# A change to a kernel

A Trainium2 kernel in raw Bass. Each change is traced through the code before it is run; then its result is given, and at the end why.

## The inputs

From the reference program:

~~~python
D_MODEL = 1024
BATCH = 1
SEQ = 512
DEPTH = 1
N_META = 16
D_MIX = 2 * D_MODEL
D_SSD = D_MIX // 2
SSD_HEAD_DIM = 64
SSD_HEADS = D_SSD // SSD_HEAD_DIM
SSD_GROUPS = 2
SSD_HEADS_PER_GROUP = SSD_HEADS // SSD_GROUPS
SSD_STATE = 128
SSD_CONV = 4
SSD_CHUNK = 256
D_XBC = D_SSD + 2 * SSD_GROUPS * SSD_STATE
D_S5 = D_MIX - D_SSD
S5_GROUP_WIDTH = 16
S5_GROUPS = D_S5 // S5_GROUP_WIDTH
S5_STATE = 64
D_FF = 4 * D_MODEL
D_IN_PROJ = D_SSD + D_XBC + SSD_HEADS + D_S5
NORM_EPS = 1e-5
DT_MIN = 0.001
DT_MAX = 0.1
_first_inputs = first_inputs
_narrow_inputs = first_inputs
DEPTH_2 = 2
CTX_LEN = 256
GRID_W = 64
CONV_DIM = 512
CONV_K = 31
NA_HEADS = 8
HEAD_DIM = 64
NA_DIM = NA_HEADS * HEAD_DIM
NA_KH_MAX = 8
NA_KW = 16
ROPE_THETA = 10000.0
FFN_DIM = 2816
FFN_CONV_K = 3
N_BRANCH = 2
EPS = 1e-6
GLU_END = 2 * CONV_DIM
QKV_END = GLU_END + 3 * NA_DIM
IN_DIM = QKV_END + N_BRANCH * D_MODEL
_drawn_inputs = setup_inputs
def setup_inputs(seed=0):
    out = dict(first_inputs(seed))
    for name, value in second_inputs(seed + 1).items():
        if name != "x":
            out[name + "_2"] = value
    return out
def setup_inputs(seed=0):
    import zlib
    import numpy as np
    out = dict(_drawn_inputs(seed))
    spreads = {}
    factors = {'lam_re': 6.675,
     'ctx_2': 2.748,
     'norm1_g_2': 8.0,
     'conv_dw_b_2': 8.0,
     'conv_ln_g_2': 8.0,
     'conv_ln_b_2': 8.0,
     'na_rpb_2': 8.0,
     'norm2_g_2': 6.392,
     'ffn_dw_b_2': 6.896,
     'final_norm_g_2': 2.837}
    for name, (base, spread) in spreads.items():
        noise = np.random.default_rng([zlib.crc32(name.encode()), seed]).standard_normal(out[name].shape)
        drawn = base * np.exp(spread * noise) if base else spread * noise
        out[name] = jnp.asarray(drawn.astype(out[name].dtype))
    for name, factor in factors.items():
        out[name] = (out[name] * factor).astype(out[name].dtype)
    return out
~~~

## The kernel

This version passes the check below. Parts that the changes do not touch are left out, as marked.

~~~python
import itertools
import math
import numpy as np
import concourse.bass as bass
import concourse.mybir as mybir
from concourse.alu_op_type import AluOpType as ALU
F32 = mybir.dt.float32
F32R = mybir.dt.float32r
ACT = mybir.ActivationFunctionType
AX = mybir.AxisListType
P = 128
DM = 1024
NT = DM // P
SEQ, N_META = 512, 16
TM = SEQ + N_META
HALF = TM // 2
# ... lines 17 to 19 left out
NCH = 5
FRONT = NCH * CHUNK - TM
S5_G, S5_H, S5_P = 64, 16, 64
LB = 8
NB = TM // LB
# ... lines 25 to 41 left out
R = 4
# ... lines 43 to 59 left out
def vec_layout():
    at = 0
    for name, n in ([("g_mix", 8), ("cw0", 12), ("cw1", 12), ("cw2", 12), ("cw3", 12), ("cb", 12),
                     ("dtb", 1), ("alog", 1), ("dskip", 8), ("g_ssd", 8), ("b_glu", 16), ("g_s5", 8),
                     ("g_mlp", 8), ("g_final", 8), ("gf2", 8), ("c", 16), ("eps5", 1), ("eps6", 1), ("halfpi", 1), ("one", 1)]
# ... lines 65 to 70 left out
NVEC = vec_layout()
CONST = {"ident": 0, "ones": 128, "ones512": 256, "tri": 384, "rot": 512, "cos": 640, "sin": 1152, "keep": 1664}
NCONST = 1664 + NCH * CHUNK
class Steps:
    def __init__(self, sem, names, first=0):
        self.sem, self.names, self.n = sem, names, len(names)
# ... lines 77 to 83 left out
    def past(self, step, i=0, back=0):
        return (i + (self.first + CREDIT - back)) * self.n + self.names.index(step) + 1
def build(nc, A, out, ud, yd, pd):
# ... lines 87 to 104 left out
    XB = NT * TM * 4
    xhi = at("xhi", [P, NT, TM], O_X, F32R)
    xlo = at("xlo", [P, NT, TM], O_X + XB, F32R)
# ... lines 108 to 117 left out
    O_V = O_C + NCONST * 4
    vec = at("vec", [P, NVEC], O_V)
# ... lines 120 to 128 left out
    ps = nc.alloc_psum_tensor("ps", [P, 8, 512], F32)
# ... lines 130 to 136 left out
    keep = cst[0:16, CONST["keep"]:CONST["keep"] + NCH * CHUNK]
    def col(name, k=0):
        return vec[:, bass.ds(VEC[name][0] + k, 1)]
    def colr(name, n, k=0):
        return vec[:, VEC[name][0] + k:VEC[name][0] + k + n]
# ... lines 142 to 149 left out
    s_cst = sem("const_landed")
# ... lines 151 to 172 left out
    def acc(s, T):
        return ps[:, 2 * s, 0:T] if T <= 512 else ps[:, 2 * s:2 * s + 2, 0:HALF]
    def flat(ap, T):
        return ap if T <= 512 else ap.rearrange("p (a b) -> p a b", a=2)
    def split_hi(act, g, i=0, rb=0):
        if g >= N_UNITS or whole(g):
            return
        s, rnd = slot(g, i, rb)
        act.wait_ge(landed[s], (raw_round(g, i, rb) + 1) * 16)
        act.wait_ge(unit_done[s], rnd + 1)
        act.activation(whi[:, s], wraw[:, s], ACT.Copy).then_inc(hi_done[s], 1)
# ... lines 184 to 194 left out
    def act_units(act, U, n, per=4):
        def body(i):
            for j in range(per):
                split_hi(act, U + j + R, i, per // R)
        loop(act, min(n, (N_UNITS - R - U) // per), body)
    def parts_of(s, T, wide):
        if not wide:
            return [(s, 0, T)]
        return [(2 * s, 0, T)] if T <= 512 else [(2 * s, 0, HALF), (2 * s + 1, HALF, TM)]
# ... lines 204 to 209 left out
    def pe_unit(pe, g, i, rb, xh, xl, T, nk=8, dual=False, wide=False, c0=0, more=None, half=None):
# ... lines 211 to 227 left out
        for kt in range(nk):
# ... lines 229 to 233 left out
        for kt in range(nk):
# ... lines 235 to 238 left out
    def pe_quad(pe, g, i, rb, xh, xl, T, nk=8, hi=None, lo=None, wide=False, c0=0, more=None, between=None, held=None, early=None):
        tail = nk - 2
        def product(j, w, x, kt, start=False, stop=False):
# ... lines 242 to 247 left out
        if whole(g):
# ... lines 249 to 256 left out
            if between:
                between()
# ... lines 259 to 268 left out
        for kt in range(tail):
# ... lines 270 to 294 left out
        if between:
            between()
# ... lines 297 to 313 left out
    NS = SA + 32 * K
    nsq = at("nsq", [P, 2, TM], NS)
    nacc = at("nacc", [P, TM], NS + 8 * TM)
    nrs = at("nrs", [P, TM], NS + 12 * TM)
    ntt = at("ntt", [P, 2, TM], NS + 16 * TM)
    nst = at("nst", [P, 2, 5], NS + 24 * TM)
    n_sq, n_acc, n_sum, n_root, n_rec, n_row, n_t, n_hi, n_lo, n_fin = (
        steps("norm_square", "sq"), steps("norm_squares_added", "acc"), steps("norm_sum", "sum"),
        steps("norm_root", "root"), steps("norm_reciprocal", "rec"), steps("norm_row", "row"),
        steps("norm_scaled", "t"), steps("norm_hi", "hi"),
# ... lines 324 to 333 left out
    def norm_add(dve, n, kt, T):
        a = nacc[:, 0:T]
        dve.wait_ge(n_sq.sem, n_sq.past("sq", squares(n) + kt))
        if kt == 0:
            if n:
                dve.wait_ge(n_sum.sem, n_sum.past("sum", n - 1))
            dve.tensor_copy(a, nsq[:, 0, 0:T]).then_inc(n_acc.sem, 1)
# ... lines 341 to 356 stand in the diff
        act.wait_ge(n_sum.sem, n_sum.past("sum", n))
        tail = T % P
        if sums is None:
            ins = act.activation(nst[:, 0, 0:R], ps[:, R:2 * R, 0:1].rearrange("p a b -> p (a b)"), ACT.Sqrt, bias=col(eps))
        elif T > P:
            ins = act.activation(nst[:, 0, 0:T // P], ps[:, sums, 0:T // P], ACT.Sqrt, bias=col(eps))
        if tail:
            ins = act.activation(nst[0:tail, 0, T // P:T // P + 1], ps[0:tail, 6, T // P:T // P + 1], ACT.Sqrt, bias=col(eps)[0:tail])
        ins.then_inc(n_root.sem, 1)
    def scaled_tile(n, kt, T):
        return ps[:, 4 + kt % 2, 0:T] if n in (NORM["l0a"], NORM["l1a"], NORM["l1b"]) else ntt[:, kt % 2, 0:T]
    def norm_hi_act(act, n, kt, T, shift=None, dst=None, one=False):
        act.wait_ge(n_t.sem, n_t.past("t", t_before[n] + kt))
        b = shift(kt) if shift else 0.0
        act.activation((x1 if one else (dst or halves(T))[0])[:, kt, 0:T], scaled_tile(n, kt, T), ACT.Identity, bias=b).then_inc(n_hi.sem, 1)
    def raw_hi_act(act, n, kt, src, g, dst):
        act.activation(dst[:, kt, 0:SEQ], src(kt), ACT.Copy, scale=g(kt)).then_inc(n_hi.sem, 1)
    def raw_row_dve(dve, n):
        r = norm_row_dve(dve, n, SEQ)
        dve.tensor_copy(nrs[:, 0:SEQ], r)
        dve.drain()
        return nrs[:, 0:SEQ]
# ... lines 379 to 381 left out
    def keep_busy(pe, bank, n):
        for _ in range(n):
            pe.matmul(ps[:, bank, 0:2 * P], ident, cst[:, 0:2 * P], start=True, stop=True)
# ... lines 385 to 395 left out
    def norm_sums_pe(pe, n, T, bank=6):
# ... lines 397 to 400 left out
    def norm_rows_pe(pe, n, T):
        pe.wait_ge(n_rec.sem, n_rec.past("rec", n))
        for j, w in token_tiles(T):
            for lo, hi in [(j * P, j * P + w)] if T <= 512 or j != 2 else [(256, 264), (264, 384)]:
                bank, at0 = (7, 0) if T <= 512 else (6, 0) if lo < HALF else (7, HALF)
                last = pe.matmul(ps[:, bank, lo - at0:hi - at0], nst[0:w, 1, j:j + 1].to_broadcast([w, P]),
                                 ident[0:w, lo - j * P:hi - j * P], start=True, stop=True)
        last.then_inc(n_row.sem, 1)
    def norm_dve(dve, n, src, T, gain, split=True, shift=None, dst=None, one=False):
        norm_rec_dve(dve, n, T)
        if split:
            norm_scale_dve(dve, n, src, T, gain, shift, dst, one)
# ... lines 413 to 419 stand in the diff
        if tail:
# ... lines 421 to 431 stand in the diff
            dve.scalar_tensor_tensor(src(kt), src(kt), gain(kt), r, ALU.mult, ALU.mult).then_inc(n_fin.sem, 1)
        dve.drain()
    def norm_scale_dve(dve, n, src, T, gain, shift=None, dst=None, one=False, also=None):
        r = norm_row_dve(dve, n, T)
        yhi, ylo = dst or halves(T)
# ... lines 437 to 443 stand in the diff
                dve.drain()
                scaled(kt + 1)
            dve.wait_ge(n_hi.sem, n_hi.past("hi", h0 + kt))
            if not one:
                b = shift(kt) if shift else 0.0
                dve.scalar_tensor_tensor(ylo[:, kt, 0:T], t(kt), b, yhi[:, kt, 0:T].bitcast(F32),
                                         ALU.add, ALU.subtract).then_inc(n_lo.sem, 1)
# ... lines 451 to 453 left out
    NORM = {"mix": 0, "ssd": 1, "s5": 2, "mlp": 3, "c0a": 4, "final1": 5, "l0a": 6, "c0b": 7, "l0b": 8,
# ... lines 455 to 470 left out
    xin = at("xin", [P, NT, TM], O_HH)
    cin = at("cin", [P, 2, 3 + TM + 1], O_HH)
    cac = at("cac", [P, 2, TM], O_HH + 8 * (TM + 4))
    zs = at("zs", [P, NT, SEQ], O_HL)
    xbc = at("xbc", [P, XBC_TILES, NCH * CHUNK], SC + 4 * NT * TM)
    ad = at("ad", [16, 2, NCH * CHUNK], TB)
    sp1 = at("sp1", [16, 2], TB + 6144)
    adt = at("adt", [P, NCH, 2, 16], TB + 6208)
    nad = at("nad", [P, NCH, 16], TB + 6848)
    dte = at("dte", [P, NCH, 16], TB + 7168)
    dca = at("dca", [P, NCH, 16], TB + 7488)
    dtx = at("dtx", [16, TM], O_H)
    dty = at("dty", [16, TM], O_H + 2112)
# ... lines 484 to 489 left out
    def proj_pe(pe):
        loop_u = lambda base, n, T, c0=0: loop(pe, n, lambda i: [
            pe_unit(pe, base + j, i, 1, xhi, xlo, T, wide=True, c0=c0) for j in range(4)])
        pe_quad(pe, U_U, 0, 0, xhi, xlo, TM, wide=True, **normed("mix"))
        loop_u(U_U + R, 1, TM)
        pe_unit(pe, U_DT, 0, 0, xhi, xlo, TM, wide=True)
        loop_u(U_XBC, 3, TM)
        loop_u(U_Z, 2, SEQ, N_META)
    def proj_act(act):
        for m in range(NT):
# ... lines 500 to 503 left out
            act.activation(uk[:, m % 2].rearrange("p k (a c) -> p a c k", a=2),
                           ps[:, 2 * s:2 * s + 2, 0:HALF].rearrange("p a (c k) -> p a c k", k=LB), ACT.Copy).then_inc(acc_free[s], 1)
            split_hi(act, U_U + m + R)
# ... lines 507 to 510 left out
        act.activation(flat(dtx[:, :], TM), ps[0:16, 2 * s:2 * s + 2, 0:HALF], ACT.Identity, bias=col("dtb")[0:16]).then_inc(acc_free[s], 1)
        act.activation(sp1[:, 0:1], col("alog")[0:16], ACT.Exp).then_inc(s_dta.sem, 1)
        split_hi(act, U_DT + R)
# ... lines 514 to 521 left out
        for m in range(XBC_TILES):
# ... lines 523 to 525 left out
            act.activation(flat(cin[:, m % 2, 3:3 + TM], TM), acc(s, TM), ACT.Copy)
            act.wait_ge(s_xbc.sem, s_xbc.past("x", m, 2))
            act.activation(flat(cac[:, m % 2], TM), acc(s, TM), ACT.Identity, scale=col("cw3", m), bias=col("cb", m)).then_inc(acc_free[s], 1)
            split_hi(act, U_XBC + m + R)
# ... lines 530 to 532 left out
        for m in range(NT):
# ... lines 534 to 536 left out
            if m < R:
                split_hi(act, U_Z + m + R)
    def proj_dve(dve):
# ... lines 540 to 556 left out
        for m in range(XBC_TILES):
# ... lines 558 to 560 left out
            for k in range(3):
                ins = dve.scalar_tensor_tensor(o, cin[:, j % 2, k:k + TM], col(f"cw{k}", m), o, ALU.mult, ALU.add)
# ... lines 563 to 571 left out
    f_c, f_r = steps("ada_turned", "cols"), steps("ada_scalar", "rows", "ada")
# ... lines 573 to 584 left out
    def ada_rows(act, a):
        act.wait_ge(ada_used, 16 * a + 16)
        act.wait_ge(f_c.sem, f_c.past("cols", a, 1))
        for part in range(4):
            h = slice(32 * part, 32 * part + 2)
            ins = act.activation(ar[h], ps[h, 3, :], ACT.Copy)
# ... lines 591 to 593 left out
    def ada_cols(act, a):
        act.wait_ge(f_c.sem, f_c.past("cols", a))
        cols = ps[:, turned_bank(a), 0:32].rearrange("p (j a c) -> p a j c", j=4, a=4)
        act.activation(mod[:, :].rearrange("p l m c -> p (l m c)")[:, 32 * a:32 * a + 32].rearrange("p (a j c) -> p a j c", a=4, j=4),
                       cols, ACT.Copy).then_inc(f_r.sem, 1)
    def ada_turn(pe, a):
        pe.wait_ge(f_r.sem, f_r.past("rows", a))
        pe.wait_ge(f_r.sem, f_r.past("ada", a, 1))
# ... lines 602 to 606 left out
    def ada_dve(dve):
        dve.wait_ge(f_r.sem, f_r.past("ada", N_ADA // 16 - 1))
# ... lines 609 to 633 left out
    d_min, d_yv, d_xe, d_cb, d_wm, d_sv = (steps("ssd_clamped", "min"), steps("ssd_y_read", "yv"), steps("ssd_x_to_end", "xe"),
                                           steps("ssd_cb_masked", "cb"), steps("ssd_weights", "wm"), steps("ssd_state", "sv"))
# ... lines 636 to 646 left out
    def ssd_prologue_pe(pe):
        all_freed(pe, U_OUT1)
        pe.wait_ge(s_dtd.sem, s_dtd.past("dt"))
        for c in range(NCH):
# ... lines 651 to 655 left out
    def ssd_turn_pe(pe, c):
# ... lines 657 to 663 left out
        for g in range(2):
            if c < NCH - 1:
# ... lines 666 to 677 left out
    def ssd_y_pe(pe, c, g):
        i = 2 * (c - 1) + g
        pe.wait_ge(d_wm.sem, d_wm.past("wm", i))
# ... lines 681 to 694 left out
    def ssd_sums_pe(pe, c):
        pe.wait_ge(d_sq.sem, d_sq.past("sq", c - 1))
        for kt in range(NT):
            last = pe.matmul(ps[:, 4, c - 1:c], xbc[:, kt, chunk(c)], ones[:, 0:1], start=kt == 0, stop=kt == NT - 1)
        if c == NCH - 1:
            last.then_inc(n_sum.sem, 1)
    def ssd_pe(pe):
        ssd_prologue_pe(pe)
        ssd_turn_pe(pe, 0)
        for c in range(1, NCH):
            a = 16 * (c - 1)
            ada = lambda b, e: ada_pe(pe, a + b, a + e) if c < NCH - 1 else None
            ssd_rows_pe(pe, c, 0)
            ssd_rows_pe(pe, c, 1)
            if c > 1:
                ada_turn(pe, c - 2)
                ssd_y_pe(pe, c - 1, 0)
                pe.wait_ge(f_r.sem, f_r.past("ada", c - 2))
# ... lines 713 to 715 left out
            ada(0, 2)
            ssd_rows_pe(pe, c, 2)
            ada(2, 4)
            if c > 1:
                ssd_y_pe(pe, c - 1, 1)
            ssd_rows_pe(pe, c, 3)
            ada(4, 8)
# ... lines 723 to 732 stand in the diff
        i = 4 * (c - 1) + q
        act.wait_ge(d_min.sem, d_min.past("min", i))
        act.wait_ge(d_ce.sem, d_ce.past("ce", 2 * (c - 1) + q // 2, 2))
        act.activation(eb[:, heads_of(q)], ps[:, 4 + q % 2].rearrange("p (h l) -> p h l", h=4), ACT.Exp).then_inc(d_eb.sem, 1)
    def ssd_decay_act(act, c, g):
        act.wait_ge(d_min.sem, d_min.past("min", 4 * (c - 1) + 2 * g + 1))
        for h in range(8 * g, 8 * g + 8):
            last = act.activation(wd[:, c % 2, h], wd[:, c % 2, h], ACT.Exp, bias=nad[:, c, h:h + 1])
        last.then_inc(d_w.sem, 1)
    def ssd_keep_act(act, c):
# ... lines 743 to 745 left out
        act.activation(btok[:, :], ps[:, 2, 0:256].rearrange("p (a b) -> p a b", a=2), ACT.Copy).then_inc(d_bt.sem, 1)
    def ssd_state_act(act, c):
        act.wait_ge(d_sv.sem, d_sv.past("sv", c - 1))
        act.wait_ge(d_y.sem, d_y.past("y", 2 * (c - 1) - 1))
        for h in range(16):
            last = act.activation(st[:, (c + 1) % 2, h], st[:, c % 2, h], ACT.Copy, scale=dca[:, c, h:h + 1])
        last.then_inc(d_sd.sem, 1)
    def ssd_square_act(act, c):
        if c < NCH - 1:
# ... lines 755 to 758 left out
    def ssd_act(act):
        act.wait_ge(d_scal.sem, d_scal.past("scal"))
        act.activation(dte[:, :], dte[:, :], ACT.Exp)
        act.activation(dca[:, :], ps[:, 3, 256:256 + 16 * NCH].rearrange("p (c h) -> p c h", c=NCH), ACT.Exp).then_inc(d_exps.sem, 1)
        ssd_keep_act(act, 0)
        for c in range(1, NCH):
# ... lines 765 to 770 left out
            if c < NCH - 1:
                ssd_keep_act(act, c)
                ssd_state_act(act, c)
            if c < NCH - 1:
# ... lines 775 to 777 left out
            if c == NCH - 1:
                act.wait_ge(ada_used, ADA_SSD)
                for g in range(U_OUT1, U_OUT1 + R):
                    split_hi(act, g)
        for kt in range(NT):
            act.wait_ge(d_gd.sem, d_gd.past("g", 1))
            raw_hi_act(act, NORM["ssd"], kt, ysrc, g1("g_ssd"), hhi)
        ssd_square_act(act, NCH - 1)
    def ssd_pool(pool):
        def gate(c):
            pool.wait_ge(d_yv.sem, d_yv.past("yv", 2 * (c - 1) + 1))
            y = Y[:, :, chunk(c - 1)]
            pool.tensor_tensor(y, y, zs[:, :, chunk(c - 1)], ALU.mult).then_inc(d_gp.sem, 1)
        all_freed(pool, U_OUT1)
        for c in range(1, NCH):
            for g in range(2):
                i = 2 * (c - 1) + g
                pool.wait_ge(d_eb.sem, d_eb.past("eb", 4 * (c - 1) + 2 * g + 1))
# ... lines 796 to 801 stand in the diff
                pool.wait_ge(ada_used, ADA_SSD)
                for g in range(U_OUT1, U_OUT1 + R):
                    split_lo(pool, g)
            if c == 2:
                pool.wait_ge(d_ph, 1)
                for k in range(PHASES_DVE, 4):
                    s5_phases(pool, k)
# ... lines 809 to 818 left out
    def ssd_x_dve(dve, c):
# ... lines 820 to 827 left out
        if c < NCH - 1:
# ... lines 829 to 841 left out
    def ssd_dve(dve):
# ... lines 843 to 847 left out
        dve.tensor_copy(adt[:, :], ps[:, 3, 64:64 + 32 * NCH].rearrange("p (c k h) -> p c k h", c=NCH, k=2))
        dve.drain()
        dve.tensor_tensor(dte[:, :], ps[:, 3, 256:256 + 16 * NCH].rearrange("p (c h) -> p c h", c=NCH), adt[:, :, 0], ALU.subtract)
        dve.tensor_scalar(nad[:, :], adt[:, :, 0], -1.0, None, ALU.mult).then_inc(d_scal.sem, 1)
        for c in range(1, NCH):
# ... lines 853 to 865 left out
            for g in range(2):
                dve.wait_ge(d_w.sem, d_w.past("w", 2 * (c - 1) + g))
                w = wd[:, c % 2, group(g)]
                dve.tensor_tensor(w, w, cbm[:, g].unsqueeze(1).to_broadcast([P, 8, CHUNK]), ALU.mult).then_inc(d_wm.sem, 1)
            if c < NCH - 1:
                ssd_state_dve(dve, c)
        c = NCH - 1
# ... lines 873 to 879 left out
        for kt in range(NT):
            raw_lo_dve(dve, NORM["ssd"], kt, ysrc, g1("g_ssd"), hhi, hlo)
    ysrc = lambda kt: Y[:, kt]
    def add_pe(pe, U, n, xh, xl, T, nk=8, hi=None, lo=None, more=None):
        pe_quad(pe, U, 0, 0, xh, xl, T, nk, hi=hi, lo=lo, more=more)
        loop(pe, n - 1, lambda i: [pe_unit(pe, U + R + j, i, 1, xh, xl, T, nk, more=more) for j in range(4)])
    def add_unit_dve(dve, g, i, rb, m, dst, T, gate=None, other=None, r=None):
# ... lines 887 to 891 left out
        d = dst[:, m, 0:T]
# ... lines 893 to 900 left out
    def add_dve(dve, U, n, dst, T, gate=None, other=None):
        loop(dve, n, lambda i: [add_unit_dve(dve, U + j, i, 1, i * 4 + j, dst, T, gate, other) for j in range(4)])
        dve.drain()
    def add_norm_dve(dve, U, n, dst, T, gate=None):
        for m in range(NT):
            add_unit_dve(dve, U + m, 0, 0, m, dst, T, gate)
# ... lines 907 to 910 left out
    def add_norm_act(act, U, n, src, T):
        added = lambda e, kt: e.wait_ge(acc_free[(U + kt) % R], read_out(U + kt))
        root_ahead(act)
        for m in range(NT):
            split_hi(act, U + m + R)
# ... lines 916 to 967 left out
    f_tab, f_v, f_l = steps("s5_tables", "tab"), steps("s5_scan", "rot", "sp"), steps("s5_lo", "lo")
# ... lines 969 to 1061 left out
    def s5_phases(eng, c):
# ... lines 1063 to 1071 left out
        elif c == 3:
            ins.then_inc(d_pp, 1)
    def s5_load(sp, i):
        if i >= 3:
            sp.wait_ge(f_y.sem, f_y.past("y", i - 3))
        for k in range(LB):
            sp.dma_start(u3[i % 3][16 * k:16 * k + 16], ud[i].rearrange("(g h) (k c) -> k h g c", g=8, k=LB)[k]).then_inc(s_u3[i % 3], 16)
# ... lines 1079 to 1153 left out
    def s5_bat_pe(pe, i):
        pe.wait_ge(f_tab.sem, f_tab.past("tab", i))
        pe.wait_ge(f_r.sem, f_r.past("ada", max([a for k, a in ADA_END.items() if k <= i - 3], default=2)))
# ... lines 1157 to 1190 left out
    def s5_y_pe(pe, i, between):
        n = NBW - 1
        pe.wait_ge(f_v.sem, f_v.past("sp", i))
# ... lines 1194 to 1203 left out
        between()
# ... lines 1205 to 1235 left out
    def s5_bat_act(act, i):
        b = head_bank(i)
        act.wait_ge(f_hd.sem, f_hd.past("bat", i))
        for r in range(2):
            act.activation(dec[:, i % 2, r, :, 1:], s5m8[:, 4 * i:4 * i + 4].unsqueeze(2).to_broadcast([P, 4, NBW - 1]), ACT.Copy)
        act.activation(bat[:, :], ps[:, b:b + 2].rearrange("p r (q m) -> p r q m", q=4), ACT.Copy).then_inc(f_a.sem, 1)
    def s5_kernel_act(act, i):
# ... lines 1243 to 1247 left out
        if i:
            act.activation(k[:, 0], ps[0:16, b + 2].rearrange("p (q m) -> p q m", q=4), ACT.Copy)
            ins = act.activation(k[:, 1].rearrange("p (a q) m -> p a q m", a=2),
                                 ps[0:16, 6:8, 256:512].rearrange("p a (q m) -> p a q m", q=2), ACT.Copy)
        else:
            ins = act.activation(k, ps[0:16, b + 2:b + 4].rearrange("p g (q m) -> p g q m", q=4), ACT.Copy)
# ... lines 1254 to 1259 left out
    def s5_hi(act, i):
        act.wait_ge(s_yr[i], 16)
        act.activation(hhi[:, i], yf[:, i % 2], ACT.Copy).then_inc(f_h.sem, 1)
# ... lines 1263 to 1268 left out
    def s5_act(act):
# ... lines 1270 to 1274 left out
        for i in range(NT):
            if i == NT - 1:
                split_hi(act, U_GLU + 2)
# ... lines 1278 to 1290 left out
            elif i == NT - 1:
                split_hi(act, U_GLU + R - 1)
            if i:
                s5_hi(act, i - 1)
            if i == NT - 2:
                for g in range(U_GLU, U_GLU + 2):
                    split_hi(act, g)
# ... lines 1298 to 1300 left out
    def glu_hi_pe(pe, kt):
        if kt == 1:
            pe.wait_ge(f_r.sem, f_r.past("ada", N_ADA // 16 - 1))
        pe.wait_ge(f_h.sem, f_h.past("hi", kt))
    def glu_act(act):
# ... lines 1306 to 1308 left out
        src = lambda kt: s5o[:, kt]
        for m in range(NT):
            g = U_GLU + 2 * m
            split_hi(act, g + R)
# ... lines 1313 to 1316 left out
            split_hi(act, g + 1 + R)
# ... lines 1318 to 1324 left out
        norm_root_act(act, n, SEQ, "eps5")
    def glu_dve(dve):
        n, src = NORM["s5"], lambda kt: s5o[:, kt]
# ... lines 1328 to 1342 left out
    def out2_act(act):
        n = NORM["mlp"]
        added = lambda e, kt: e.wait_ge(acc_free[(U_OUT2 + kt) % R], read_out(U_OUT2 + kt))
        for m in range(NT):
            split_hi(act, U_OUT2 + m + R)
# ... lines 1348 to 1351 left out
        for kt in range(NT):
# ... lines 1353 to 1355 left out
        norm_root_act(act, n, SEQ, "eps5")
# ... lines 1357 to 1364 left out
        for kt in range(NT):
# ... lines 1366 to 1368 left out
    def raw_pe(pe, U, n, xh, xl, sums, late=None):
        pe_quad(pe, U, 0, 0, xh, xl, SEQ, early=sums, between=lambda: norm_rows_pe(pe, NORM[n], SEQ), **normed(n))
# ... lines 1371 to 1377 left out
    def raw_sums_ssd(pe):
        for c in range(1, NCH):
# ... lines 1380 to 1384 left out
    def mlp_pe(pe):
        n = NORM["mlp"]
        def chunk(c, b, last=False):
            pe_quad(pe, U_FF + 16 * b, c, 4, xah, xal, SEQ, early=None if b else lambda: norm_sums_pe(pe, n, SEQ),
                    between=None if b else lambda: norm_rows_pe(pe, n, SEQ), **normed("mlp"))
# ... lines 1390 to 1402 left out
    def mlp_act(act, context):
        act.dma_start(resc[:, :], A["ctxT"]).then_inc(s_c, 16)
        first = NORM["c0a"]
        def chunk(c):
            for m in range(8):
# ... lines 1408 to 1410 left out
                split_hi(act, U_FF + m + R, c, 4)
                act.wait_ge(m_v.sem, m_v.past("v", c * 8 + m))
                act.activation(hhi[:, m], rv[:, m % 2], ACT.Copy).then_inc(m_h.sem, 1)
                for kt in (2 * m, 2 * m + 1) if c is LAST and m < 4 else ():
                    norm_square(act, first, kt, context.src, CTX, lambda e, kt: e.wait_ge(s_c, 16))
            if c is not LAST:
                for m in range(8):
                    split_hi(act, U_FF + 8 + m + R, c, 4)
        loop(act, LAST, chunk)
        chunk(LAST)
        norm_root_act(act, first, CTX, "eps6")
        for m in range(R):
            split_hi(act, N_B1 - 8 + m + R)
        for kt in range(NT):
            norm_hi_act(act, first, kt, CTX, context.modv(0), one=True)
# ... lines 1426 to 1428 left out
        norm_root_act(act, NORM["final1"], SEQ, "eps5")
    def mlp_dve(dve, context):
# ... lines 1431 to 1457 left out
        norm_scale_dve(dve, first, context.src, CTX, context.gain(0), context.modv(0), one=True)
# ... lines 1459 to 1501 left out
    class Pass:
        def __init__(self, key, layer, lat, U):
# ... lines 1504 to 1522 left out
            self.c_a, self.c_p = s("conv_a", "sq0", "sq1", "sq2", "sq3", "root", passes=1), s("conv_p", "mu", "var", "row", passes=1)
# ... lines 1524 to 1534 left out
        def src(self, kt):
            return self.res[:, kt, 0:self.T]
        def gain(self, k):
            return lambda kt: gm[:, self.l, k, kt, self.ci:self.ci + 1]
# ... lines 1539 to 1564 left out
    def kv_act(act, p, then):
        n = then.norm(0)
        for kt in range(NT):
            norm_square(act, n, kt, then.src, then.T, SUMS[then.key + "a"])
        for j in range(4):
            s, rnd = slot(p.U + j)
            act.wait_ge(unit_done[s], rnd + 2)
            act.activation(kctx[:, j], ps[:, s, 0:p.T], ACT.Copy).then_inc(acc_free[s], 1)
            if j == 0:
                norm_root_act(act, n, then.T, "eps6")
            split_hi(act, p.U + j + R)
        for j in range(4):
# ... lines 1577 to 1579 left out
            act.activation(gv[:, j], ps[:, s, 0:p.T], ACT.Copy).then_inc(acc_free[s], 1)
            split_hi(act, g + R)
            for kt in ((0, 1), (2, 3), (4,), (5, 6, 7))[j]:
                norm_hi_act(act, n, kt, then.T, then.modv(0))
    def kv_dve(dve, p, then):
        n = then.norm(0)
        for kt in range(NT):
            norm_add(dve, n, kt, then.T)
        norm_rec_dve(dve, n, then.T)
        norm_scale_dve(dve, n, then.src, then.T, then.gain(0), then.modv(0))
# ... lines 1590 to 1619 left out
        for kt in range(NT):
# ... lines 1621 to 1623 left out
        for kt in range(NT):
# ... lines 1625 to 1670 left out
    def values_pe(pe, p, n):
# ... lines 1672 to 1674 left out
        if j == 0:
# ... lines 1676 to 1678 left out
            elif hp:
# ... lines 1680 to 1691 left out
    def mix_pe(pe, p):
        xh = whole_of(p, xah)
        if p.one:
            pe_quad(pe, p.U, 0, 0, xh, xal, p.T, between=lambda: norm_sums_pe(pe, NORM["final1"], SEQ), **normed(p.key + "a"))
            norm_rows_pe(pe, NORM["final1"], SEQ)
        elif p.l == 0:
# ... lines 1698 to 1734 left out
    def evac_act(act, p, g):
# ... lines 1736 to 1739 left out
        if k == "gate":
            if h % 4 == 0:
                act.wait_ge(p.a_pv.sem, p.a_pv.past("values", h // 4 * p.nj + p.nj - 1))
            act.activation(gt[:, h, 0:p.T], a, ACT.Sigmoid if g >= p.U + 30 else ACT.Copy).then_inc(acc_free[s], 1)
        elif k == "v":
            if h:
                act.wait_ge(p.x_v.sem, p.x_v.past("done", 3 * h - 1 if p.lat else h - 1))
            act.activation(bycol(vraw[:, 0:p.T]) if p.lat else vraw[:, 0:p.T], grid(a) if p.lat else a, ACT.Copy).then_inc(acc_free[s], 1)
        elif p.lat:
# ... lines 1749 to 1751 left out
            act.activation(raw[:, i], a, ACT.Copy, scale=DH ** -0.5 if k == "q" else 1.0).then_inc(acc_free[s], 1)
        else:
            o = heads[h][0][:, 0:p.T] if k == "q" else kctx[:, h]
            act.activation(o, a, ACT.Copy, scale=DH ** -0.5 if k == "q" else 1.0).then_inc(acc_free[s], 1)
        split_hi(act, g + R)
    def copied_act(act, p, n):
        act.wait_ge(p.a_turn.sem, p.a_turn.past("turned", n))
        act.wait_ge(p.a_pv.sem, p.a_pv.past("values", n, 1))
        act.activation(pT[:, :, 0:p.W], ps[:, 6:8, 0:p.W], ACT.Copy).then_inc(p.a_pt.sem, 1)
    def exps_act(act, p, n):
        hp, j = divmod(n, p.nj)
        act.wait_ge(p.a_max.sem, p.a_max.past("max", n))
        if p.lat and hp < 3:
            act.dma_start(biasb[:, j], A["attn_bias"][p.l, hp + 1][:, :, j]).then_inc(s_bias[j], 16)
# ... lines 1766 to 1770 left out
    def scale_act(act, p, n):
        c = 2 * (n % 2)
        act.wait_ge(p.a_rec.sem, p.a_rec.past("rec", n))
        for h in range(2):
            x = pex[:, h, 0:p.W]
            ins = act.activation(x, x, ACT.Copy, scale=sm[:, 2, c + h:c + h + 1])
        ins.then_inc(p.a_sc.sem, 1)
    def out_hi_act(act, p, hp):
        src, o = ps[:, 2, 0:p.T], whole_of(p, hhi)[:, 4 + hp, 0:p.T]
        act.wait_ge(p.a_pv.sem, p.a_pv.past("values", hp * p.nj + p.nj - 1))
        act.activation(grid(o) if p.lat else o, bycol(src) if p.lat else src, ACT.Copy).then_inc(p.o_a.sem, 1)
# ... lines 1782 to 1784 left out
    def mix_act(act, p):
        T = p.T
        for m in range(4):
            g = p.U + 2 * m
            split_hi(act, g + R)
# ... lines 1790 to 1793 left out
            split_hi(act, g + 1 + R)
        if p.lat:
            for j in range(4):
                act.dma_start(biasb[:, j], A["attn_bias"][p.l, 0][:, :, j]).then_inc(s_bias[j], 16)
# ... lines 1798 to 1829 left out
        for m in range(4):
# ... lines 1831 to 1836 left out
            act.activation(hhi[:, m, 0:T], cn[:, m, 0:T], ACT.Copy).then_inc(p.c_h.sem, 1)
# ... lines 1838 to 1885 left out
        src, o, h = ps[:, 2, 0:p.T], hlo[:, 4 + hp, 0:p.T], hhi[:, 4 + hp, 0:p.T].bitcast(F32)
# ... lines 1887 to 1896 left out
    def mix_dve(dve, p):
        T, l = p.T, p.l
# ... lines 1899 to 1921 left out
        for n in range(p.N + 2):
            if n < p.N:
# ... lines 1924 to 1926 left out
                elif p.lat:
# ... lines 1928 to 1953 left out
        dve.wait_ge(p.c_a.sem, p.c_a.past("root"))
        dve.reciprocal(lst[:, 1, 0:T // P], lst[:, 0, 0:T // P]).then_inc(p.c_r.sem, 1)
        dve.wait_ge(p.c_p.sem, p.c_p.past("row"))
# ... lines 1957 to 1975 left out
        T, l = p.T, p.l
# ... lines 1977 to 1997 left out
        def product(g, w, x, kt, start=False, stop=False):
# ... lines 1999 to 2038 left out
        for kt in range(2):
# ... lines 2040 to 2083 left out
    def merge_act(act, p, then=None):
# ... lines 2085 to 2088 left out
        split_hi(act, p.U + 36 + R)
        for m in range(NT):
            if m + 1 < NT:
                split_hi(act, p.U + 37 + m + R)
            act.wait_ge(p.m_v.sem, p.m_v.past("v", m))
            act.activation(mhi[:, m, 0:p.T], merged(p, m), ACT.Copy).then_inc(p.m_h.sem, 1)
    def merge_dve(dve, p, then=None):
        T = p.T
# ... lines 2097 to 2122 left out
    def ffn_pe(pe, p, q):
        for U, D, t0, n in ffn_units(p):
# ... lines 2125 to 2129 left out
            elif not t0:
# ... lines 2131 to 2136 left out
            elif q:
# ... lines 2138 to 2150 left out
        for kt in range(nk):
# ... lines 2152 to 2158 left out
        pe_quad(pe, D, 0, 0, h2hi, h2lo, T, nk, more=(hi, lo), **ready)
# ... lines 2160 to 2165 left out
    def last_down_act(act, D):
# ... lines 2167 to 2169 left out
        for j in range(R):
            split_hi(act, D + j + R)
# ... lines 2172 to 2176 left out
        for kt in range(NT):
            norm_square(act, n, kt, c1.src, CTX, added)
        split_hi(act, U_KV)
        norm_root_act(act, n, CTX, "eps6")
        for kt in range(NT):
            norm_hi_act(act, n, kt, CTX, c1.modv(0), (xkhi, xklo))
            if kt == 3:
                split_hi(act, U_KV + 1)
        split_hi(act, U_KV + 2)
        split_hi(act, U_KV + 3)
    def last_down_dve(dve, D, p, q):
# ... lines 2188 to 2195 left out
        for kt in range(NT):
# ... lines 2197 to 2200 left out
        norm_scale_dve(dve, n, c1.src, CTX, c1.gain(0), c1.modv(0), (xkhi, xklo), also=lambda kt: add(1) if kt == 2 else add(2) if kt == 5 else None)
        add(3)
        dve.drain()
    def out_latent_pe(pe, p, q):
# ... lines 2205 to 2215 left out
        keep_busy(pe, 7, 4)
# ... lines 2217 to 2219 left out
    def out_latent_act(act, p, q):
        for kt in range(NT):
            norm_square(act, q.norm(1), kt, q.src, q.T, SUMS["c0b"])
        norm_root_act(act, q.norm(1), q.T, "eps6")
        for m in range(R):
            split_hi(act, p.U + 44 + m + R)
        for kt in range(NT):
            norm_hi_act(act, q.norm(1), kt, q.T, q.modv(3), (xchi, xclo))
        added = lambda e, kt: e.wait_ge(acc_free[(p.U + 44 + kt) % R], read_out(p.U + 44 + kt))
        for m in range(NT):
            if m >= R:
                split_hi(act, p.U + 44 + m + R)
            norm_square(act, p.norm(1), m, p.src, p.T, added)
        norm_act(act, p.norm(1), p.T, "eps6", True, p.modv(3), sums=7)
    def out_latent_dve(dve, p, q):
        for kt in range(NT):
# ... lines 2236 to 2239 left out
        norm_scale_dve(dve, q.norm(1), q.src, q.T, q.gain(1), q.modv(3), (xchi, xclo))
# ... lines 2241 to 2245 left out
        norm_dve(dve, p.norm(1), p.src, p.T, p.gain(1), True, p.modv(3))
    def ffn_act(act, p, q):
        T, l = p.T, p.l
        W = T + CTX if q else T
        f, gated, h = (f2, g2, h2hi) if q else (fa, fs[:, :, 1], hhi)
        for U, D, t0, n in ffn_units(p):
            def hi(m):
                act.wait_ge(p.f_v.sem, p.f_v.past("h", t0 + m))
                act.activation(h[:, m, 0:W], gated[:, m % 2, 0:W], ACT.Copy).then_inc(p.f_h.sem, 1)
            for m in range(n):
                t, j = t0 + m, m % 2
                for k, name in enumerate("ag"):
# ... lines 2258 to 2267 left out
                    split_hi(act, g + R)
# ... lines 2269 to 2276 left out
            elif p.after is None or t0 + n < FF2_TILES:
# ... lines 2278 to 2280 left out
    def ffn_dve(dve, p, q):
        T, l = p.T, p.l
        W = T + CTX if q else T
        f, gated, h, hl = (f2, g2, h2hi, h2lo) if q else (fa, fs[:, :, 1], hhi, hlo)
        for U, D, t0, n in ffn_units(p):
# ... lines 2286 to 2312 left out
            elif p.after is None or t0 + n < FF2_TILES:
# ... lines 2314 to 2324 left out
    def out_context_act(act, p, then):
        n = then.norm(0)
        norm_root_act(act, n, then.T, "eps6")
        for kt in range(NT):
            norm_hi_act(act, n, kt, then.T, then.modv(0))
        for m in range(R, NT):
            split_hi(act, p.U + 44 + m + R)
    def out_context_dve(dve, p, then):
# ... lines 2333 to 2337 left out
        norm_scale_dve(dve, n, then.src, then.T, then.gain(0), then.modv(0), also=lambda kt: add(R + kt // 2) if kt % 2 else None)
    def norm_all(eng, p, k):
        name = p.key + "ab"[k]
        n = NORM[name]
        shift = p.modv(3 * k)
        def act_part(act):
# ... lines 2344 to 2346 left out
            norm_act(act, n, p.T, "eps6", True, shift, dst=(xkhi, xklo) if p.key == "c1" else None, sums=None if name == "l1b" else 6)
        def dve_part(dve):
# ... lines 2349 to 2351 left out
            norm_dve(dve, n, p.src, p.T, p.gain(k), True, shift, dst=(xkhi, xklo) if p.key == "c1" else None)
        return {"act": act_part, "pe": lambda pe: norm_pe(pe, n, p.T), "dve": dve_part}[eng]
    with nc.Block() as block:
        @block.sync
        def _(sp):
            sp.dma_start(pm[:, 0:3], A["s5_lam"]).then_inc(s_5in, 16)
            for h in range(4):
                sp.dma_start(xin[:, 2 * h:2 * h + 2], A["x0T"][:, 2 * h:2 * h + 2]).then_inc(s_in[h], 16)
            def load(g, row, i=0, rb=0):
                s = g % R
                if whole(g - R):
                    sp.wait_ge(unit_done[s], slot(g, i, rb)[1] + 1)
                elif g >= R:
                    sp.wait_ge(lo_done[s], freed_round(g, i, rb))
                sp.dma_start(wraw[:, s], A["stream"][row]).then_inc(landed[s], 16)
            def segment(g, row, n):
# ... lines 2368 to 2373 stand in the diff
            sp.dma_start(cst[:, 256:], A["consts"][:, 256:]).then_inc(s_more, 16)
            segment(R, R, U_OUT1 - R)
            sp.wait_ge(e_pv.sem, e_pv.past("kept"))
            sp.wait_ge(e_pa.sem, e_pa.past("mag"))
            sp.dma_start(pd, kept[:, :]).then_inc(s_kept, 16)
            segment(U_OUT1, U_OUT1, R)
            def unit_worked(sp, g):
                s, rnd = slot(g)
                sp.wait_ge(unit_done[s], rnd + 2)
            def load_ada(u):
                s, rnd = ada_slot(u)
                if u == ADA_SSD:
                    sp.wait_ge(ada_used, ADA_SSD)
                if u < RA:
                    unit_worked(sp, U_Z + R + (s - U_Z) % R)
                elif u < ADA_SSD or u >= ADA_SSD + RA:
                    sp.wait_ge(ada_used, u - RA + 1)
                else:
                    unit_worked(sp, U_OUT1 + R + (s - U_OUT1) % R)
                sp.dma_start(wada[:, s], A["w_ada"][u]).then_inc(ada_landed[s], 16)
# ... lines 2394 to 2396 left out
            sp.wait_ge(s_kept, 16)
            sp.wait_ge(n_lo.sem, n_lo.past("lo", 2 * NT - 1))
            sp.wait_ge(d_sq.sem, d_sq.past("sq", NCH - 2))
            sp.dma_start(ks[:, :], pd).then_inc(s_back, 16)
            sp.dma_start(cc5[:, :], A["s5_bc"][:, 2:4]).then_inc(s_5c, 16)
            sp.wait_ge(n_sum.sem, n_sum.past("sum", NORM["ssd"]))
            sp.dma_start(d5[:, :], A["s5_d"]).then_inc(s_5c, 16)
            for b in range(2):
                sp.wait_ge(s_uw[b], 16 * (NT // 2))
            for i in range(2):
                s5_load(sp, i)
            for i in range(NT):
# ... lines 2409 to 2411 left out
                if i + 2 < NT:
                    s5_load(sp, i + 2)
# ... lines 2414 to 2417 left out
            s5_y_out(sp, NT - 1)
            s5_y_back(sp, NT - 1)
# ... lines 2420 to 2424 left out
            for j in range(8):
                load(U_KV + j, N_B1 + N_LAYER + 8 + 3 * (j % 4) + 1 + j // 4)
            segment(U_KV + 8, N_B1 + N_LAYER, N_LAYER)
            for kt in range(0, NT, 2):
                sp.wait_ge(n_fin.sem, n_fin.past("fin", NT + kt + 1))
                sp.dma_start(out[:, kt:kt + 2], res[:, kt:kt + 2]).then_inc(s_out, 16)
            sp.wait_ge(s_out, 16 * (NT // 2))
# ... lines 2432 to 2442 stand in the diff
            raw_pe(pe, U_OUT1, "ssd", hhi, hlo, lambda: raw_sums_ssd(pe), lambda: s5_first_pe(pe))
            s5_pe(pe)
            add_pe(pe, U_GLU, 4, hhi, hlo, SEQ, hi=lambda pe, kt: glu_hi_pe(pe, kt),
                   lo=lambda pe, kt: pe.wait_ge(f_l.sem, f_l.past("lo", kt)))
            raw_pe(pe, U_OUT2, "s5", xah, xal, lambda: norm_sums_pe(pe, NORM["s5"], SEQ))
            keep_busy(pe, 5, 4)
            mlp_pe(pe)
            for p in passes:
# ... lines 2451 to 2460 left out
                elif p.l == 0:
                    out_latent_pe(pe, p, passes[0])
                    ffn_pe(pe, p, passes[0])
                else:
                    add_pe(pe, p.U + 44, 2, mhi, mlo, p.T, hi=lambda pe, kt: pe.wait_ge(p.m_h.sem, p.m_h.past("hi", kt)),
                           lo=lambda pe, kt: pe.wait_ge(p.m_l.sem, p.m_l.past("lo", kt)))
                    keep_busy(pe, 5, 6)
                    norm_last_sums_pe(pe, p.norm(1), p.T)
                    norm_rows_pe(pe, p.norm(1), p.T)
                    keep_busy(pe, 6, 2)
                    ffn_pe(pe, p, None)
            keep_busy(pe, 5, 3)
            norm_last_sums_pe(pe, NORM["final2"], SEQ)
            norm_rows_pe(pe, NORM["final2"], SEQ)
# ... lines 2475 to 2489 stand in the diff
            ssd_act(act)
            act.dma_start(res[:, :], A["x0T"][:, :, N_META:]).then_inc(s_x, 16)
            norm_root_act(act, NORM["ssd"], SEQ, "eps5", 4)
            act_units(act, U_OUT1, 1)
            s5_act(act)
            glu_act(act)
            out2_act(act)
            mlp_act(act, passes[0])
            for p in passes:
# ... lines 2499 to 2505 left out
                elif p.l == 0:
# ... lines 2507 to 2512 left out
            norm_act(act, NORM["final2"], SEQ, "eps6", split=False, sums=None)
        @block.vector
        def _(dve):
            s5_param_dve(dve)
            for kt in range(NT):
                norm_add(dve, NORM["mix"], kt, TM)
            dve.wait_ge(s_cst, 32)
            norm_dve(dve, NORM["mix"], lambda kt: xin[:, kt], TM, g1("g_mix"))
# ... lines 2521 to 2542 left out
            for p in passes:
# ... lines 2544 to 2550 left out
                elif p.l == 0:
# ... lines 2552 to 2557 left out
            norm_dve(dve, NORM["final2"], rsrc, SEQ, g1("gf2"), split=False)
# ... lines 2559 to 2589 left out
def consts():
# ... lines 2591 to 2610 left out
    c[0:16, CONST["keep"]:] = np.arange(NCH * CHUNK) % CHUNK != 0
# ... lines 2612 to 2670 left out
def packed_vectors(a):
# ... lines 2672 to 2687 left out
    v[:, VEC["eps5"][0]] = 1e-5
# ... lines 2689 to 2720 left out
def arrays_of(a):
# ... lines 2722 to 2728 left out
    out = {
        "x0T": fm(h0), "ctxT": fm(a["ctx_2"][0]), "vecs": packed_vectors(a), "consts": consts(),
# ... lines 2731 to 2734 left out
def kernel(**inputs):
# ... lines 2736 to 2739 left out
    A = {k: nc.dram_tensor(k, v.shape, F32, kind="ExternalInput").ap() for k, v in arrays.items()}
    out = nc.dram_tensor("outT", (P, NT, SEQ), F32, kind="ExternalOutput").ap()
    ud = nc.dram_tensor("s5_u", (NT, P, TM), F32, kind="Internal").ap()
    yd = nc.dram_tensor("s5_y", (2, P, SEQ), F32, kind="Internal").ap()
    pd = nc.dram_tensor("s5_p", (P, S5_KEPT), F32, kind="Internal").ap()
    build(nc, A, out, ud, yd, pd)
# ... lines 2746 to 2748 left out
~~~

## The check

Each version is built for the chip and then run in the instruction-level simulator with its race detector on. The run must end, and the outputs must be finite and agree with the reference within bounds. A version can fail by a data race, a semaphore race, a deadlock, NaN or inf, wrong values, a read of memory that it has not written, or a refusal by the build. The simulator fills memory that was never written with NaN and refuses most reads of bytes that still belong to an earlier tile.

## Change 1, to the kernel above

~~~diff
--- before.py
+++ after.py
@@ -341,16 +341,20 @@
         else:
             dve.drain()
             dve.tensor_tensor(a, a, nsq[:, kt % 2, 0:T], ALU.add).then_inc(n_acc.sem, 1)
-    def norm_act(act, n, T, eps, split=True, shift=None, dst=None, sums=6, one=False, between=None):
+    def norm_act(act, n, T, eps, split=True, shift=None, dst=None, sums=6, one=False):
         norm_root_act(act, n, T, eps, sums)
-        if between:
-            between()
-        if T > 512:
-            act.wait_ge(n_row.sem, n_row.past("row", n))
-            act.activation(flat(nrs[:, 0:T], T), ps[:, 6:8, 0:HALF], ACT.Copy).then_inc(n_root.sem, 1)
         if split:
             for kt in range(NT):
                 norm_hi_act(act, n, kt, T, shift, dst, one)
+    def norm_first_act(act):
+        n = NORM["mix"]
+        norm_root_act(act, n, TM, "eps5")
+        for g in range(R - 1):
+            split_hi(act, g)
+        for kt in range(NT):
+            norm_hi_act(act, n, kt, TM)
+            if kt == 1:
+                split_hi(act, R - 1)
     def root_ahead(act):
         act.activation(ahead[:, 0:1], col("eps6"), ACT.Sqrt)
     def norm_root_act(act, n, T, eps, sums=6):
@@ -413,7 +417,7 @@
         else:
             norm_in_place_dve(dve, n, src, T, gain)
     def norm_rec_dve(dve, n, T):
-        dve.wait_ge(n_root.sem, n_root.past("root", n + (1 if n else 0)))
+        dve.wait_ge(n_root.sem, n_root.past("root", n))
         tail = T % P
         if T > P:
             ins = dve.reciprocal(nst[:, 1, 0:T // P], nst[:, 0, 0:T // P])
@@ -421,11 +425,8 @@
             ins = dve.reciprocal(nst[0:tail, 1, T // P:T // P + 1], nst[0:tail, 0, T // P:T // P + 1])
         ins.then_inc(n_rec.sem, 1)
     def norm_row_dve(dve, n, T):
-        if T > 512:
-            dve.wait_ge(n_root.sem, n_root.past("root", 1))
-            return nrs[:, 0:T]
         dve.wait_ge(n_row.sem, n_row.past("row", n))
-        return ps[:, 7, 0:T]
+        return ps[:, 7, 0:T] if T <= 512 else ps[:, 6:8, 0:HALF]
     def norm_in_place_dve(dve, n, src, T, gain):
         r = norm_row_dve(dve, n, T)
         for kt in range(NT):
@@ -437,7 +438,12 @@
         h0 = hi_before[n]
         t = lambda kt: scaled_tile(n, kt, T)
         def scaled(kt):
-            dve.scalar_tensor_tensor(t(kt), src(kt), gain(kt), r, ALU.mult, ALU.mult).then_inc(n_t.sem, 1)
+            if T <= 512 or kt < 2:
+                dve.scalar_tensor_tensor(flat(t(kt), T), flat(src(kt), T), gain(kt), r, ALU.mult, ALU.mult).then_inc(n_t.sem, 1)
+            else:
+                dve.scalar_tensor_tensor(t(kt), src(kt), gain(kt), nrs[:, 0:T], ALU.mult, ALU.mult).then_inc(n_t.sem, 1)
+            if T > 512 and kt == 0:
+                dve.tensor_copy(flat(nrs[:, 0:T], T), r)
         scaled(0)
         for kt in range(NT):
             if kt + 1 < NT:
@@ -723,10 +729,10 @@
             if c == 1:
                 ssd_state_pe(pe, 0)
             ssd_turn_pe(pe, c)
-            ada(8, 12)
+            ada(8, 14)
             if c < NCH - 1:
                 ssd_state_pe(pe, c)
-            ada(12, 16)
+            ada(14, 16)
         for g in range(2):
             ssd_y_pe(pe, NCH - 1, g)
     def ssd_grow_act(act, c, q):
@@ -796,6 +802,8 @@
                 pool.wait_ge(d_y.sem, d_y.past("y", i, 2))
                 pool.tensor_tensor(ce[:, group(g)], eb[:, group(g)], xbc[:, 10 + g, chunk(c)].unsqueeze(1).to_broadcast([P, 8, CHUNK]),
                                    ALU.mult).then_inc(d_ce.sem, 1)
+            if c == NCH - 1:
+                pool.wait_ge(d_wm.sem, d_wm.past("wm", 2 * (NCH - 1) - 1))
             if c > 1:
                 gate(c - 1)
             if c == NCH - 1:
@@ -2368,6 +2376,7 @@
                 loop(sp, n // R, lambda i: [load(g + j, i * R + (row + j), i, 1) for j in range(R)])
                 for j in range(n - n % R, n):
                     load(g + j, row + j)
+            sp.dma_start(vec[:, :], A["vecs"]).then_inc(s_cst, 16)
             for g in range(R):
                 load(g, g)
             sp.dma_start(bin5[:, :], A["s5_bc"][:, 0:2]).then_inc(s_5b, 16)
@@ -2432,11 +2441,11 @@
         @block.tensor
         def _(pe):
             pe.wait_ge(s_cst, 32)
-            keep_busy(pe, 5, 6)
+            keep_busy(pe, 5, 4)
             norm_sums_pe(pe, NORM["mix"], TM)
-            keep_busy(pe, 5, 4)
+            keep_busy(pe, 5, 1)
             norm_rows_pe(pe, NORM["mix"], TM)
-            keep_busy(pe, 5, 4)
+            keep_busy(pe, 5, 3)
             proj_pe(pe)
             ssd_pe(pe)
             keep_busy(pe, 5, 4)
@@ -2475,15 +2484,12 @@
         @block.scalar
         def _(act):
             act.dma_start(cst[:, 0:256], A["consts"][:, 0:256]).then_inc(s_cst, 16)
-            act.dma_start(vec[:, :], A["vecs"]).then_inc(s_cst, 16)
             s5_exp_act(act)
             for kt in range(NT):
                 norm_square(act, NORM["mix"], kt, lambda kt: xin[:, kt], TM, lambda e, kt: e.wait_ge(s_in[kt // 2], 16))
             act.wait_ge(s_cst, 32)
             root_ahead(act)
-            for g in range(2):
-                split_hi(act, g)
-            norm_act(act, NORM["mix"], TM, "eps5", between=lambda: [split_hi(act, g) for g in (2, 3)])
+            norm_first_act(act)
             s5_sin_act(act)
             act.activation(cs[:, :], colr("c", 16).rearrange("p (k c) -> p k c", c=2), ACT.Silu).then_inc(s_cs, 1)
             proj_act(act)
~~~

### Trace

1. Hunks in order.
- `norm_act` loses `between` and the `T > 512` copy of the row from banks 6 and 7 into `nrs`, with its second `n_root` increment. `norm_first_act` is new: root, split_hi of 0, 1, 2, then hi tiles, with split_hi(3) after tile 1.
- `norm_rec_dve` waits for root `n` instead of `n + 1` when `n > 0`.
- `norm_row_dve` returns `ps[:, 6:8, 0:HALF]` for `T > 512`, after waiting on `n_row`.
- `scaled` reads PSUM for kt 0 and 1 and `nrs` afterwards. VectorE writes `nrs` after kt 0.
- `ssd_pe`: the ada pieces (8,12),(12,16) become (8,14),(14,16).
- `ssd_pool`: at c = 4 a wait on `d_wm` comes before gate(3).
- The `vec` load moves from the scalar queue to the sync queue, still on `s_cst`.
- PE `keep_busy` counts go from 6, 4, 4 to 4, 1, 3 on bank 5.
- The scalar block calls `norm_first_act`.

2. Root counts. Previously norm 0 gave two increments (root and row copy) and each later norm one, so norm n needed n + 2 counts, which `past("root", n + 1)` expressed. Now norm 0 gives one, by `ins.then_inc(n_root.sem, 1)`, and norm n needs n + 1, which is `past("root", n)`. For n = 0, 1 and the last the index fits. The old `past("root", 1)` in `norm_row_dve` is gone too, so nothing printed still expects the extra count. TM is used only with "mix" in the printed norm calls, so no other norm depended on the removed branch.

3. Row read by VectorE. PE writes `ps[:, 6, 0:264]` and `ps[:, 7, 0:264]` in `norm_rows_pe`: for j = 2 it splits 256..264 into bank 6 and 264..384 into bank 7 from column 0. The last piece, j = 4, covers tokens 512..528 at bank 7 columns 248..264. `last.then_inc(n_row.sem, 1)` is on the last matmul, and matmuls complete in program order. `dve.wait_ge(n_row.sem, ...)` precedes the reads. The ScalarE read of the bank 6 sums is over before `n_root`, which VectorE's reciprocals wait for, and their `n_rec` gates the rows. No writer meets that reader.

4. Shapes and legality. With T = 528, `flat(t(kt), T)` is [P, 2, 264] of `ntt`, since "mix" is not among the norms kept in PSUM. `flat(src(kt), T)` is [P, 2, 264] of `xin`, and r is [P, 2, 264] of PSUM. The instruction takes one PSUM tensor input and one SBUF input. The Trainium skill's PSUM page allows VectorE at most one tensor input from PSUM, so it is legal. The copy is fp32 from PSUM to `flat(nrs[:, 0:528])`, with equal shapes.

5. Is `nrs` read before it lands? Order on VectorE: scaled(0), copy to `nrs`, then trip kt = 0: `dve.drain()`, scaled(1) from PSUM. Trip kt = 1: drain, scaled(2) from `nrs`. Two drains stand between the copy and the first reader. The VectorE page denies that the implicit flush secures same-engine visibility, but these are explicit drain instructions. At kt = 7 nothing further is scaled. The whole 528 elements are written, so no NaN comes from `nrs`.

6. Reuse of `ntt`. scaled(2) overwrites slot 0. VectorE has passed the wait for hi(0) and issued lo(0), and the drain ends that read. The middle trip, scaled(5) over slot 1, has hi(3) and lo(3) behind it. Unchanged protocol, and it holds.

7. Who can overwrite banks 6 and 7 while VectorE still reads them? Formerly ScalarE copied the row before any hi tile, so PE's wait on hi(0) implied that the banks were read. That ordering is now gone. With `wide=True`, slot 3 owns banks 6 and 7 (`2 * s`), and PE could begin tile 0 after hi(0), while the copy and scaled(1) still read them. A matmul there would be a bank conflict.
The new order answers this: `if kt == 1: split_hi(act, R - 1)`. split_hi(3) comes after norm_hi_act(1) on ScalarE's FIFO queue, and that waits for `n_t` of tile 1, raised by scaled(1) on completion. The drain before scaled(1) means that the copy is also done. Hence `hi_done[3]` implies all three PSUM reads are over. Any product of unit 3 needs `whi[3]`, or `wlo`, which is the remainder after it, so slot 3's matmuls need that increment. The body of `pe_quad` that carries the wait is left out, but the weight operand cannot be used without it.

8. Does the late split_hi(3) make a cycle? ScalarE's hi(0), hi(1) wait only for `n_t`. scaled(1) waits for neither PE's quad nor hi(1): it follows scaled(0), the copy and a drain. PE may stall at unit 3 of tile 0, then ScalarE proceeds. VectorE's lo(0) needs hi(0) only. Units 0 to 3 are each still split once, so the `hi_done` counts are unchanged.

9. `keep_busy` writes bank 5 only, on PE, and nothing reads bank 5 there. The later start matmul of slot 2 runs on the same engine in order. Fewer fillers carry no wait.

10. `s_cst`. The constants (16) come from the scalar queue and the vectors (16) from sync. All printed waits ask for 32, and the DMA page says only the full amount means that data landed. With a total of 32, both must be complete, whatever the issuing engine. `root_ahead`, `norm_first_act` and the gain reads follow waits for 32. The sync load waits for nothing, so it cannot stall.

11. The ada split. The pieces still cover 0..16 exactly once: 2, 4, 8, 14, 16. Does a break at 14 inside an accumulation matter? Breaks at 2 already cut in the same way with other PE work between. The body of `ssd_state_pe` is left out, so its banks are not visible. It already ran at break 12 while earlier rows waited in bank 3, since `ada_rows` waits for `16 * a + 16`. Loads are released by `ada_used` from PE's own consumption, not by the state matmuls, so two more units ahead of the state create no printed cycle.

12. Pool wait. At c = 4 the target is `past("wm", 2 * 4 - 1)` = index 7, which VectorE raises at c = 4, g = 1: 2 * 3 + 1 = 7. So the index exists. Does VectorE need gate(3) first? It needs `d_w` 7, whose ScalarE producer `ssd_decay_act` waits for `d_min`. Pool has already issued both `ce` products of chunk 4 before the wait, so PE's y products are not starved. Lines 765 to 770 and 853 to 865, where a square or a gate might precede the decay, are left out; no printed line makes wm 7 depend on gate(3). The removed overlap is only timing.

13. Weighing. The counts match, `nrs` has a writer and drains, and the `s_cst` total is kept. The riskiest new access is VectorE's read of banks 6 and 7 against slot 3's first matmul, closed by `split_hi(act, R - 1)` after tile 1. The residual risk is a hidden cycle through the new Pool wait. The forecast is that the version passes.

Verdict before the run: it passes the check (chance of passing: 84 in 100).

### Result

The version passed the check. It also gave the right result on a Trainium2 chip.

## Why change 1 passed

A near version failed with a data race:

~~~text
PsumBankConflict: PSUM bank conflict (core 0): DVE READ(ps) and the earlier Activation READ(ps) both use PSUM bank 6, partitions 0-31, and nothing orders them: the earlier instruction is Activation instruction #20 and engine DVE is only synchronized with Activation instructions through #15.
Prior Instruction I-13564 : ACT Activation wait:S[norm_row]>=5 out=[dt.float32@nrs_72_set:[[528, 128], [1, 528]]] in=[dt.float32@ps_set+3072:[[4096, 128], [512, 2], [1, 264]], 0, 1, 0] func=ActivationFunctionType.Copy  update:S[norm_root]++1
[cut]
~~~

From that version to this one:

~~~diff
--- before.py
+++ after.py
@@ -354,8 +354,5 @@
         for kt in range(NT):
             norm_hi_act(act, n, kt, TM)
-            if kt == 0:
-                act.wait_ge(n_row.sem, n_row.past("row", n))
-                act.activation(flat(nrs[:, 0:TM], TM), ps[:, 6:8, 0:HALF], ACT.Copy).then_inc(n_root.sem, 1)
-            elif kt == 1:
+            if kt == 1:
                 split_hi(act, R - 1)
     def root_ahead(act):
@@ -421,5 +418,5 @@
             norm_in_place_dve(dve, n, src, T, gain)
     def norm_rec_dve(dve, n, T):
-        dve.wait_ge(n_root.sem, n_root.past("root", n + (1 if n else 0)))
+        dve.wait_ge(n_root.sem, n_root.past("root", n))
         tail = T % P
         if T > P:
@@ -444,7 +441,8 @@
             if T <= 512 or kt < 2:
                 dve.scalar_tensor_tensor(flat(t(kt), T), flat(src(kt), T), gain(kt), r, ALU.mult, ALU.mult).then_inc(n_t.sem, 1)
-                return
-            dve.wait_ge(n_root.sem, n_root.past("root", 1))
-            dve.scalar_tensor_tensor(t(kt), src(kt), gain(kt), nrs[:, 0:T], ALU.mult, ALU.mult).then_inc(n_t.sem, 1)
+            else:
+                dve.scalar_tensor_tensor(t(kt), src(kt), gain(kt), nrs[:, 0:T], ALU.mult, ALU.mult).then_inc(n_t.sem, 1)
+            if T > 512 and kt == 0:
+                dve.tensor_copy(flat(nrs[:, 0:T], T), r)
         scaled(0)
         for kt in range(NT):
~~~

The row sits in PSUM banks 6 and 7, and VectorE now reads it three times: `scaled(0)`, the copy `dve.tensor_copy(flat(nrs[:, 0:T], T), r)`, and `scaled(1)`. The easiest break is another engine touching those banks meanwhile. By the Trainium skill's PSUM page, two engines may not access one bank and quadrant at once, even if both only read.

The near version broke this. ScalarE ran `act.activation(flat(nrs[:, 0:TM], TM), ps[:, 6:8, 0:HALF], ACT.Copy)` after tile 0, while VectorE's `scaled(1)` still used `r`. VectorE waited for that copy's increment only from tile 2 on. The message names the copy as `I-13564` and a VectorE read of bank 6. That the VectorE read is `scaled(1)` is likely, not printed.

Here the copy is on VectorE, so all row reads share one engine. ScalarE's last earlier read, the square root of the sums, ends before `n_root`, for which `norm_rec_dve` waits. With the copy goes its `n_root` increment, and `n_root.past("root", n)` matches.

The next writer is slot 3's product in banks 6 and 7. It needs `split_hi(act, R - 1)`, which follows ScalarE's wait for tile 1 and so VectorE's last row read. Drains order the `nrs` copy before `scaled(2)`.

The trace in hindsight. The forecast was right. Step 7 decided it: it ties slot 3's first product to the end of VectorE's three row reads. Step 3 orders ScalarE's square root of the sums before them, and step 2 recounts `n_root`. The trace never asked outright whether a ScalarE read could meet a VectorE read, the fault of the near version; steps 1 and 3 hold the needed facts.

Steps 7, 11 and 12 lean on left-out bodies: the weight wait in `pe_quad`, the banks of `ssd_state_pe`, and the lines before the decay. The pass shows no cycle through the new Pool wait and no conflict seen there by the checker.

To carry over. When a PSUM row that several instructions read is copied out by another engine, list every reader of the bank by engine, reads against reads included. When the copy moves, recount its semaphore and find what now holds back the bank's next writer.
